# A change to a kernel

A Trainium2 kernel in raw Bass. Each change is traced through the code before it is run; then its result is given, and at the end why.

## The inputs

From the reference program:

~~~python
D_MODEL = 1024
BATCH = 1
SEQ = 1024
DEPTH = 1
GRID_W = 64
CTX_LEN = 256
MLSTM_HEADS = 4
MLSTM_DH = 128
MLSTM_W = MLSTM_HEADS * MLSTM_DH
MLSTM_CHUNK = 64
QK_CONV = 3
N_GATES = 4 * MLSTM_HEADS
ATTN_HEADS = 8
KV_HEADS = 2
ATTN_DH = 64
ATTN_W = ATTN_HEADS * ATTN_DH
KV_W = KV_HEADS * ATTN_DH
GQA_GROUP = ATTN_HEADS // KV_HEADS
WINDOW = 128
ATTN_BLOCK = 128
ROPE_BASE = 10000.0
ROPE_AXIS_PAIRS = ATTN_DH // 4
MIX_W = MLSTM_W + ATTN_W
IN_SPLITS = (2 * MLSTM_W, 3 * MLSTM_W, 4 * MLSTM_W, 4 * MLSTM_W + N_GATES,
             4 * MLSTM_W + N_GATES + ATTN_W, 4 * MLSTM_W + N_GATES + ATTN_W + KV_W)
IN_COLS = 4 * MLSTM_W + N_GATES + ATTN_W + 2 * KV_W
D_FF = 2816
FFN_CONV = 3
EPS = 1e-6
POOL_WINDOWS = (2, 4, 8, 16)
POOL_GROUP = D_MODEL // 8
POOL_WIDTH = len(POOL_WINDOWS) * POOL_GROUP
DIL_PAIRS = ((128, 1), (512, 4), (2048, 16))
DIL_HEADS_PER_GROUP = 4
DIL_HEADS = len(DIL_PAIRS) * DIL_HEADS_PER_GROUP
DIL_HEAD_DIM = 64
REL_BUCKETS = 32
def setup_inputs(seed=0):
    out = dict(first_inputs(seed))
    for name, value in second_inputs(seed + 1).items():
        if name != "x":
            out[name + "_2"] = value
    return out
def setup_inputs(seed=0):
    import zlib
    import numpy as np
    out = dict(_drawn_inputs(seed))
    spreads = {}
    factors = {'ctx': 2.746,
     'norm_mix': 8.0,
     'norm_ffn': 7.132,
     'qk_conv_b': 64.0,
     'mlstm_norm': 8.0,
     'attn_sink': 8.0,
     'ffn_conv_b': 8.0,
     'attn_norm_g_2': 4.157,
     'pool_scale_2': 6.547,
     's5_a_re_2': 64.0,
     's5_a_im_2': 28.352,
     's5_log_dt_2': 30.144,
     's5_b_re_2': 40.448,
     's5_b_im_2': 39.688,
     's5_c_re_2': 40.776,
     's5_c_im_2': 39.776,
     'ffn_norm_g_2': 13.094,
     'final_norm_g_2': 8.019,
     'rel_bias_2': 3.092}
    for name, (base, spread) in spreads.items():
        noise = np.random.default_rng([zlib.crc32(name.encode()), seed]).standard_normal(out[name].shape)
        drawn = base * np.exp(spread * noise) if base else spread * noise
        out[name] = jnp.asarray(drawn.astype(out[name].dtype))
    for name, factor in factors.items():
        out[name] = (out[name] * factor).astype(out[name].dtype)
    return out
~~~

## The kernel

This version passes the check below. Parts that the changes do not touch are left out, as marked.

~~~python
from contextlib import ExitStack
import numpy as np
import concourse.bass as bass
from concourse import mybir
F32 = mybir.dt.float32
F32R = mybir.dt.float32r
ALU = mybir.AluOpType
ACT = mybir.ActivationFunctionType
AX = mybir.AxisListType
P = 128
D = 1024
DK = D // P
T = 1024
TC = 256
TA = T + TC
NB = T // P
# ... lines 17 to 35 left out
        self.sem, self.base = sem, 0
class Chain:
    def __init__(self, sem):
        self.sem, self.eng, self.base, self.n = sem, None, 0, 0
# ... lines 40 to 61 left out
        self.ps = ctx.enter_context(nc.psum_tensor("ps", [P, 8, BANK], F32))
# ... lines 63 to 70 left out
    def sem(self, name):
        sem = self.nc.alloc_semaphore(name=name)
        if not self.lasting:
            self.stage_sems.append(sem)
        return sem
# ... lines 76 to 79 left out
    def sb(self, name, shape, ctx=None, dtype=F32):
        self.names[name] = self.names.get(name, 0) + 1
        if self.names[name] > 1:
            name = f"{name}_{self.names[name]}"
        return (ctx or self.ctx).enter_context(self.nc.sbuf_tensor(name, shape, dtype))
# ... lines 85 to 196 left out
        ident, ones = c.sb("ident", [P, P]), c.sb("ones", [P, P])
# ... lines 198 to 242 left out
def opening(c, io, xT, ident, ones, ada, gains, gainx, h, h_hi, h_lo, x_saved, s5):
# ... lines 244 to 247 left out
    with ExitStack() as tmp:
# ... lines 249 to 266 left out
        vec_loaded, vec_turned, vec_ready, sc_ready, cleared, picked, dt_ready = (
            c.sem("op_" + n) for n in ("vec_loaded", "vec_turned", "vec", "sc", "cleared", "picked", "dt"))
        row_loaded, saved, wa_loaded = ([c.sem(f"op_{n}{s}") for s in range(count)] for n, count in (("rows", 4), ("saved", 2), ("wa", 5)))
        rooted, inverted, raw_turned, raw_dve, raw_act, n_turned, n_dve, n_act, squared = (
            c.sem("op_" + n) for n in ("root", "inverse", "raw", "raw_dve", "raw_act", "n", "n_dve", "n_act", "squared"))
# ... lines 272 to 286 left out
        with nc.Block() as block:
# ... lines 288 to 328 left out
            def _(pe):
# ... lines 330 to 355 left out
                def turn(g):
                    pe.wait_ge(row_copied, g + 1)
                    if g == 0:
                        pe.wait_ge(picked, 1)
                        pe.wait_ge(vec_ready, 1)
                    if g == EARLY:
                        pe.wait_ge(ada_early, 1)
                    for m in range(WC // P):
                        last = nc.tensor.matmul(acc[:, (WC // P) * g + m, :], ada_rows[:, g % 2, m * P:(m + 1) * P], pick[:, :], start=True, stop=True)
                    last.then_inc(turned, 1)
                def mod(g):
                    if g:
                        turn(g - 1)
                    else:
                        pe.wait_ge(sc_ready, 1)
# ... lines 371 to 390 left out
            def _(dve):
                step, s5dve = c.dve.on(dve), prep.dve(dve)
                both = lambda m0, m1: nc.vector.tensor_tensor(ada[:, m0:m1, :], acc[:, m0:m1, :],
                                                              c.vec[:, 0, 64 + m0:64 + m1].unsqueeze(2).to_broadcast([P, m1 - m0, 2]), ALU.add)
                gain = lambda j, at, who, g: nc.vector.scalar_tensor_tensor(gainx[:, j, :], ada[:, at:at + DK, who], 1.0, gains[:, g, :], ALU.add, ALU.mult)
                def constants():
# ... lines 397 to 399 left out
                    nc.vector.tensor_copy(vec_rows[32:48, 2, :].rearrange("q (g s) -> q g s", g=2),
                                          dt_rows[32:48, :].unsqueeze(2).to_broadcast([16, 2, 64])).then_inc(dt_ready, 1)
# ... lines 402 to 405 left out
                def inverse(b):
                    dve.wait_ge(rooted, b + 1)
                    step(nc.vector.reciprocal(rs[:, b:b + 1], ss[:, b:b + 1]))
                    if b >= 2:
                        dve.wait_ge(n_turned, b - 1)
                    nc.vector.tensor_scalar(diag[:, b % 2, :], ident[:, :], rs[:, b:b + 1], None, ALU.mult).then_inc(inverted, 1)
# ... lines 412 to 432 left out
                for b in range(LAST):
# ... lines 434 to 440 left out
                    if b < NBA:
                        inverse(b)
# ... lines 443 to 453 left out
            def _(act):
# ... lines 455 to 464 left out
                def conditioned():
                    act.wait_ge(vec_ready, 1)
                    act.wait_ge(cleared, 1)
                    nc.scalar.activation(sc[:, :, 0:2], c.vec[:, 0, 48:64].rearrange("p (j k) -> p k j", j=2), ACT.Silu).then_inc(sc_ready, 1)
# ... lines 469 to 511 left out
                for b in range(NBA, LAST):
                    for i in range(2):
                        mod_row(2 * b + i)
                        for k in range(4 * (b - NBA) + 2 * i, 4 * (b - NBA) + 2 * i + 2):
                            if k >= 2:
                                modulate(k, 0, T, 0)
                            modulate(k, T, TC, 1)
# ... lines 519 to 544 left out
class TileStream:
    def __init__(self, c, name, jobs, hi, lo, bank, bufs, per=3):
        self.per, self.products = per, 3 * DK // per
        self.c, self.jobs, self.hi, self.lo, self.bank = c, jobs, hi, lo, bank
# ... lines 549 to 555 left out
        for i, (loads, chunks, put, turn) in enumerate(jobs):
# ... lines 557 to 629 left out
    def pe(self, pe):
        nc, ps = self.c.nc, self.c.ps
        for slot in range(self.slots):
# ... lines 633 to 646 left out
            if j == self.per - 1 and q - 1 in self.turn_no:
                self.turn(pe, q - 1)
            yield
    def turn(self, pe, q):
        i, ci, at, size = self.chunks[q]
        bank, ident, stage, place = self.jobs[i][3]
        pe.wait_ge(self.emptied[q % 2], q // 2 + 1)
        if self.turn_no[q]:
            pe.wait_ge(self.taken, self.turn_no[q])
        for b in range(size // P):
            last = self.c.nc.tensor.transpose(self.c.ps[:, bank, b * P:(b + 1) * P], stage[:, at + b * P:at + (b + 1) * P], ident[:, :])
        last.then_inc(self.turned, 1)
# ... lines 659 to 690 left out
def attention(c, io, h_hi, h_lo, scratch, ident, mix_saved, qk_saved, bufs, gates):
    nc = c.nc
    w_in = io["w_in"][0].rearrange("(k p) n -> p k n", p=P)
    with ExitStack() as tmp:
        flat = scratch[:, :, :].rearrange("p k t -> p (k t)")
        qT = flat[:, 0:4 * T].rearrange("p (g t) -> p g t", g=4)
        kT = flat[:, 4 * T:4 * T + 2 * TA].rearrange("p (g t) -> p g t", g=KVH)
        va = flat[:, 4 * T + 2 * TA:4 * T + 3 * TA].rearrange("p (b e) -> p b e", e=P)
        PADW = TA + 3
        ys, og = c.sb("ys", [P, 2, T], tmp), c.sb("og", [P, 2, T], tmp)
        pads, tap = c.sb("pads", [P, 2, PADW], tmp), c.sb("tap", [P, PADW - 2], tmp)
        W = 3 * P
        stage = c.sb("stage", [P, TA], tmp)
        rope, swap = c.sb("rope", [P, 2, T], tmp), c.sb("swap", [P, P], tmp)
        mask, sink = c.sb("band", [P, W], tmp), c.sb("sink", [P, AH], tmp)
# ... lines 706 to 719 stand in the diff
            return [(0, w_in[:, :, at:at + P])]
        def to_stage(m):
            def put(eng, ci, at, size, acc):
                if m:
                    eng.wait_ge(roped, m)
                if m == 1:
                    eng.wait_ge(st_.turned, 3)
                if m == 0 and ci == 2:
                    c.act.on(nc.scalar)(nc.scalar.mul(kT[0:64, 0, T:TA], acc[0:64], 0.125))
                    return nc.scalar.mul(kT[64:128, 1, T:TA], acc[64:128], 0.125)
# ... lines 730 to 736 left out
        def values_take(eng, b, n, acc):
            return eng.tensor_copy(va[:, b:b + n, :], acc) if eng is nc.vector else eng.copy(va[:, b:b + n, :], acc)
        def gate_put(m):
            def put(eng, ci, at, size, acc):
                if m >= 2:
                    eng.wait_ge(gate_stored, 32)
# ... lines 743 to 767 left out
        after = lambda n, chunks, slot: st_.per * (st_.first[job_of[n] + 1] + chunks) + slot
# ... lines 769 to 785 left out
        def side_pe(pe):
            def rotate(m):
# ... lines 788 to 792 left out
                if units_before(m):
                    pe.wait_ge(band_read, units_before(m))
# ... lines 795 to 797 left out
            def scores(u):
# ... lines 799 to 803 left out
                if u:
                    pe.wait_ge(band_read, u)
                    pe.wait_ge(ctx_read, u)
                if u >= 2:
                    pe.wait_ge(t_c0, u - 1)
                if u >= 3:
                    pe.wait_ge(y_out, u - 2)
# ... lines 811 to 814 left out
                for h, r in enumerate(part):
                    last = nc.tensor.matmul(c.ps[:, C + h, 0:TC], q[h], kT[r, g // 2, T:TA], start=True, stop=True)
                last.then_inc(sc_ready, 1)
            def tile_at(x):
                return (TR + x // 4, (x % 4) * P) if x < 8 else (C, TC + (x - 8) * P)
            def turn(u):
                lo, hi, off = band(units[u][0])
                nk = (hi - lo) // P + 2
                pe.wait_ge(exp_ready, u + 1)
                if u:
                    pe.wait_ge(t_dve, u)
                    pe.wait_ge(t_act, u)
                if u == 0:
                    st_.wait_job(pe, 1)
                    pe.wait_ge(st_.taken, 3)
                if u + 1 < N:
                    pe.wait_ge(ctx_read, u + 2)
                for x in range(2 * nk):
                    bank, at = tile_at(x)
                    last = nc.tensor.transpose(c.ps[:, bank, at:at + P], lg[:, u % 2, x // nk, (x % nk) * P:(x % nk + 1) * P], ident[:, :])
                last.then_inc(t_ready, 1)
            def outputs(u):
                n, g = units[u]
                lo, hi, off = band(n)
                nk = (hi - lo) // P + 2
                pe.wait_ge(t_dve, u + 1)
                pe.wait_ge(t_act, u + 1)
                if u + 2 < N:
# ... lines 843 to 859 stand in the diff
                elif kind == "s" and u < N:
# ... lines 861 to 871 stand in the diff
            def rotate(m):
                dve.wait_ge(swapped, m + 1)
                sw = c.ps[:, A:A + 2, :].rearrange("p b t -> p (b t)")
                for lo, hi, dst, s in ([(0, P, qT[:, m - 1, :], 1.0)] if m else
                                       [(0, 64, kT[0:64, 0, 0:T], 0.125), (64, P, kT[64:128, 1, 0:T], 0.125)]):
                    step(nc.vector.scalar_tensor_tensor(dst, sw[lo:hi, :], s, rope[lo:hi, 1, :], ALU.mult, ALU.mult))
                    step(nc.vector.scalar_tensor_tensor(stage[lo:hi, 0:T], stage[lo:hi, 0:T], s, rope[lo:hi, 0, :], ALU.mult, ALU.mult))
                    step(nc.vector.tensor_tensor(dst, dst, stage[lo:hi, 0:T], ALU.add))
                dve.nop().then_inc(roped, 1)
            def top(u):
                n, g = units[u]
# ... lines 883 to 886 left out
                dve.wait_ge(sc_ready, u + 1)
                if u >= 2:
                    dve.wait_ge(t_ready, u - 1)
                step(nc.vector.tensor_tensor(lg[:, s, :, 0:bw], c.ps[:, A:A + 2, 0:bw],
                                             mask[:, off:off + bw].unsqueeze(1).to_broadcast([P, 2, bw]), ALU.add))
                dve.nop().then_inc(band_read, 1)
                step(nc.vector.tensor_copy(lg[:, s, :, bw + TC], sink[:, 2 * g:2 * g + 2]))
                dve.wait_ge(ctx_read, u + 1)
                step(nc.vector.tensor_reduce(st[:, u % 4, 0, :], lg[:, s, :, 0:bw + TC + 1], AX.X, ALU.max))
                step(nc.vector.tensor_scalar(st[:, u % 4, 0, :], st[:, u % 4, 0, :], -1.0, None, ALU.mult))
                dve.nop().then_inc(max_ready, 1)
            def turned(u):
                dve.wait_ge(t_ready, u + 1)
# ... lines 900 to 914 stand in the diff
                elif kind == "s" and u < N:
                    top(u)
# ... lines 917 to 922 stand in the diff
            step = c.act.on(act)
            def context(u):
                lo, hi, off = band(units[u][0])
                bw, s = hi - lo, u % 2
                act.wait_ge(sc_ready, u + 1)
                if u >= 2:
                    act.wait_ge(t_ready, u - 1)
                nc.scalar.copy(lg[:, s, :, bw:bw + TC], c.ps[:, C:C + 2, 0:TC]).then_inc(ctx_read, 1)
            def exps(u):
                lo, hi, off = band(units[u][0])
# ... lines 933 to 939 stand in the diff
                last.then_inc(exp_ready, 1)
            def turned(u):
                nk = (band(units[u][0])[1] - band(units[u][0])[0]) // P + 2
                act.wait_ge(t_ready, u + 1)
                if u >= 2:
                    act.wait_ge(pv_ready, u - 1)
                to = pt[:, u % 2].rearrange("p h x q -> p (h x q)")
                if nk == 5:
                    nc.scalar.copy(to[:, 2 * BANK:2 * BANK + 2 * P], c.ps[:, C, TC:TC + 2 * P]).then_inc(t_c0, 1)
# ... lines 949 to 960 stand in the diff
                        context(u)
                    if u == 0:
                        exps(0)
                elif kind == "o":
                    if u + 2 < N:
# ... lines 966 to 972 stand in the diff
        def side_sp(sp):
            for kind, u in plan:
                if kind == "rope" and u == 0:
                    sp.dma_start(swap[:, :], io["k_swap"]).then_inc(consts, 16)
                    sp.dma_start(rope[:, :, :], io["k_rope"]).then_inc(consts, 16)
                    sp.dma_start(mask[:, :], io["k_band"]).then_inc(consts, 16)
                    sp.dma_start(sink[:, :], bass.AP(io["attn_sink"].tensor, 0, [[0, P], [1, AH]])).then_inc(consts, 16)
                if kind == "rope" and u == 1:
                    sp.wait_ge(roped, 1)
                    st_.wait_job(sp, 0)
                    sp.dma_start(kT[64:128, 0, :], kT[0:64, 0, :]).then_inc(dup, 16)
                    sp.dma_start(kT[0:64, 1, :], kT[64:128, 1, :]).then_inc(dup, 16)
                if kind == "t" and u and u % NB == 0:
                    g = u // NB - 1
                    sp.wait_ge(y_out, NB * (g + 1))
                    sp.dma_start(mix_saved[:, 4 + g, :], ys[:, g % 2, :]).then_inc(y_stored[g % 2], 16)
                yield
        def stream_dve(dve):
            step = c.dve.on(dve)
            for slot, _ in enumerate(st_.dve(dve)):
                if slot in conv_at:
# ... lines 994 to 1001 left out
                    elif j == 1:
# ... lines 1003 to 1006 left out
        def stream_act(act):
            for slot, _ in enumerate(st_.act(act)):
                if slot in gate_at:
                    for m in (2 * gate_at[slot], 2 * gate_at[slot] + 1):
                        st_.wait_job(act, job_of[f"o{m}"])
                    nc.scalar.activation(og[:, :, :], og[:, :, :], ACT.Sigmoid).then_inc(gated, 1)
                yield
        def stream_sp(sp):
# ... lines 1015 to 1019 left out
            for slot, _ in enumerate(st_.sp(sp)):
                if slot in saved_at:
                    save(saved_at[slot])
                if slot in stored_at:
                    x = stored_at[slot]
                    sp.wait_ge(gated, x + 1)
                    for m in (2 * x, 2 * x + 1):
                        sp.dma_start(mix_saved[:, m, :], og[:, m % 2, :]).then_inc(gate_stored, 16)
# ... lines 1028 to 1063 left out
    return feed[0], make[0], ((tap_saved, 32 * 2 * MH), (y_stored[0], 16 * 2), (y_stored[1], 16 * 2), (gate_stored, 16 * 4))
def mlstm(c, io, st, ahead, late, xT, ident, mix_saved, qk_saved, ada, x_saved, s2):
    nc = c.nc
    R = 32 + MH
# ... lines 1068 to 1077 left out
    with ExitStack() as tmp:
        stage = c.sb("v_stage", [P, TA], tmp)
        li, lf, C = (c.sb("gate_" + n, [R, TA], tmp) for n in ("i", "f", "c"))
        gb = c.sb("gb", [R, 2], tmp)
        zero = c.sb("zero", [R, P], tmp)
        small = c.sb("small", [R, 4, NBA], tmp)
        fall = c.sb("fall", [R, NBA], tmp)
# ... lines 1085 to 1089 left out
        def gate_put(eng, ci, at, size, acc):
            eng.wait_ge(cleared, 1)
            chain = c.dve.on(eng) if eng is nc.vector else c.act.on(eng)
            for x, (d, dst) in enumerate(((0, li), (0, lf), (1, li), (1, lf))):
                if ci == 2:
                    to = slice(0, TC)
                elif d:
                    to = slice(TA - at - size, TA - at)
                else:
                    to = slice(TC + at, TC + at + size)
# ... lines 1100 to 1104 left out
        def v_put(m):
            def put(eng, ci, at, size, acc):
                if m:
                    eng.wait_ge(st.turned, 3 * m)
# ... lines 1109 to 1118 left out
        st.jobs[0][2] = gate_put
        for m in range(MH):
            st.jobs[1 + m][2:4] = v_put(m), (TURN, ident, stage, v_take(m))
        order = []
        for slot in range(st.slots):
# ... lines 1124 to 1128 left out
        spans = [(slice(T, TA), slice(0, TC)), (slice(0, T), slice(TC, TA))]
        natural = ((slice(T, TA), slice(0, TC)), (slice(0, T), slice(TC, TA)))
        def gates_dve(dve):
            step = c.dve.on(dve)
            st.wait_job(dve, 0)
# ... lines 1134 to 1141 left out
            step(nc.vector.scalar_tensor_tensor(lf[:, :], lf[:, :], 0.0, C[:, :], ALU.min, ALU.subtract))
# ... lines 1143 to 1151 left out
            for b in range(NBA):
                cut = slice(b * P, (b + 1) * P)
                step(nc.vector.tensor_tensor_scan(C[:, cut], zero[:, :], li[:, cut], NEG, ALU.add, ALU.max))
# ... lines 1155 to 1158 left out
            step(nc.vector.tensor_tensor(small[:, 1, :], blk(C)[:, :, P - 1], small[:, 0, :], ALU.add))
# ... lines 1160 to 1164 left out
            before = small[:, 2, 1:NBA - 1].unsqueeze(2).to_broadcast([R, NB, P])
            step(nc.vector.tensor_tensor(blk(C)[:, 2:NBA, :], blk(C)[:, 2:NBA, :], before, ALU.max))
            yield
            step(nc.vector.tensor_tensor(lf[:, TC:TA], lf[:, TC:TA], C[:, TC:TA], ALU.add))
            yield
            for d in range(2):
                step(nc.vector.tensor_scalar(flat[64 + 32 * d:64 + 32 * d + MH, at + TA + 1:at + TA + 1 + T], rev(lf[rows_of(d), TC:TA], d), -1.0, 88.0, ALU.mult, ALU.min))
                yield
            step(nc.vector.tensor_tensor(blk(lf)[:, 2:NBA, :], before, blk(C)[:, 2:NBA, :], ALU.subtract))
            yield
            for d in range(2):
                step(nc.vector.tensor_copy(carry[rows_of(d), :], rev(lf[rows_of(d), TC:TA], d)))
                yield
                step(nc.vector.tensor_scalar(negC[rows_of(d), :], rev(C[rows_of(d), TC:TA], d), -1.0, None, ALU.mult))
# ... lines 1179 to 1186 left out
            step(nc.vector.tensor_tensor(blk(li), blk(li), small[:, 1, :].unsqueeze(2).to_broadcast([R, NBA, P]), ALU.add))
            yield
            for d in range(2):
                for nat_s, proc_s in natural:
                    step(nc.vector.tensor_copy(C[rows_of(d), nat_s], rev(li[rows_of(d), proc_s], d)))
# ... lines 1192 to 1203 left out
        def gates_act(act):
            step = c.act.on(act)
            act.wait_ge(soft_wanted, 1)
            step(nc.scalar.activation(C[:, :], lf[:, :], ACT.Abs))
            step(nc.scalar.activation(C[:, :], C[:, :], ACT.Exp, scale=-1.0))
            step(nc.scalar.activation(C[:, :], C[:, :], ACT.Ln, bias=1.0))
# ... lines 1210 to 1227 left out
        def gates_pe(pe):
# ... lines 1229 to 1238 left out
            for b in range(NBA):
                for w, src in enumerate((lf, C)):
# ... lines 1241 to 1251 left out
        with nc.Block() as block:
# ... lines 1253 to 1274 left out
            def _(pe):
                woven_by(order, st.pe(pe), gates_pe(pe))
            @block.vector
            def _(dve):
                woven_by(order, st.dve(dve), gates_dve(dve))
            @block.scalar
            def _(act):
                woven_by(order, st.act(act), gates_act(act))
# ... lines 1283 to 1291 left out
    def __init__(self, load, split, bank, early, vector=None):
        self.load, self.split, self.bank, self.early, self.vector = load, split, bank, early, vector
# ... lines 1294 to 1315 left out
def product_norm(c, name, w, k_tiles, src, x, gate, first, bufs, h, gain, shift=None, outer=None, save=None, other=None, ahead=None, in_place=False, kept=None, lead=None, follow=None):
    nc = c.nc
    K, R, DEFER = k_tiles, 5, 4
# ... lines 1319 to 1393 left out
    def scalar(act):
        step = c.act.on(act)
# ... lines 1396 to 1401 left out
        def inverse(half):
            mean = c.ps[:, late[-1] if half == 0 else mean_bank, :]
            act.wait_ge(mean_ready, half + 1)
            if half == 0:
                act.wait_ge(added, 1)
            else:
                act.wait_ge(squared, 2 * DK)
            nc.scalar.activation(r1(half), mean, ACT.Ln, scale=1.0 / D, bias=c.eps[:, 0:1]).then_inc(mean_read, 1)
            act.wait_ge(mean_read, (half + 1) if outer is None else 3 * half + 1)
            if outer is not None:
                step(nc.scalar.activation(root(half), r1(half), ACT.Exp, scale=-1.0))
                act.nop().then_inc(mean_read, 1)
            nc.scalar.activation(r1(half), r1(half), ACT.Exp, scale=-0.5).then_inc(r_ready, 1)
            if outer is not None:
                act.wait_ge(mean_read, 3 * half + 3)
                step(nc.scalar.activation(r12(half), root(half), ACT.Ln, scale=1.0 / D, bias=c.eps[:, 0:1]))
                act.wait_ge(r_ready, 2 * half + 1)
                nc.scalar.activation(r12(half), r12(half), ACT.Exp, scale=-0.5).then_inc(r_ready, 1)
# ... lines 1420 to 1445 left out
    def vector(dve):
        step = c.dve.on(dve)
# ... lines 1448 to 1475 left out
        def inverse(half):
            if outer is None:
                dve.wait_ge(r_ready, half + 1)
                return
            dve.wait_ge(mean_ready, half + 1)
            dve.wait_ge(mean_read, 3 * half + 2)
            nc.vector.tensor_tensor(root(half), c.ps[:, late[0] if half == 0 else mean_bank + 1, :], root(half), ALU.mult).then_inc(mean_read, 1)
            dve.wait_ge(r_ready, 2 * half + 2)
            step(nc.vector.tensor_tensor(r12(half), r12(half), r1(half), ALU.mult))
# ... lines 1485 to 1535 left out
        step = c.pool.on(pool)
# ... lines 1537 to 1614 left out
def seven_down(c, name, w, x, gate, first, h, gain, outer, save, ahead, kept, lead):
    nc = c.nc
    KH, R, S, H, DONE = FK // 2, 5, 4, DK // 2, 2
    N = 7 * KH
# ... lines 1619 to 1624 left out
    lo = put("lo", [P, R, 2, BANK], F32R, H_AT + 4 * S * BANK + 8 * R * BANK)
# ... lines 1626 to 1638 left out
    bank = lambda q, j: c.ps[:, (ODD if q % 2 else EVEN)[j], :]
# ... lines 1640 to 1691 left out
    def scalar(act):
        step = c.act.on(act)
# ... lines 1694 to 1697 left out
        def inverse(half):
            mean = bank(half, 0)
            act.wait_ge(mean_ready, half + 1)
            nc.scalar.activation(r1(half), mean, ACT.Ln, scale=1.0 / D, bias=c.eps[:, 0:1]).then_inc(mean_read, 1)
            act.wait_ge(mean_read, (half + 1) if outer is None else 3 * half + 1)
            if outer is not None:
                step(nc.scalar.activation(root(half), r1(half), ACT.Exp, scale=-1.0))
                act.nop().then_inc(mean_read, 1)
            nc.scalar.activation(r1(half), r1(half), ACT.Exp, scale=-0.5).then_inc(r_ready, 1)
            if outer is not None:
                act.wait_ge(mean_read, 3 * half + 3)
                step(nc.scalar.activation(r12(half), root(half), ACT.Ln, scale=1.0 / D, bias=c.eps[:, 0:1]))
                act.wait_ge(r_ready, 2 * half + 1)
                nc.scalar.activation(r12(half), r12(half), ACT.Exp, scale=-0.5).then_inc(r_ready, 1)
# ... lines 1712 to 1747 left out
    def vector(dve):
        step = c.dve.on(dve)
# ... lines 1750 to 1772 left out
        def inverse(half):
            if outer is None:
                dve.wait_ge(r_ready, half + 1)
                return
            dve.wait_ge(mean_ready, half + 1)
            dve.wait_ge(mean_read, 3 * half + 2)
            nc.vector.tensor_tensor(root(half), bank(half, 1), root(half), ALU.mult).then_inc(mean_read, 1)
            dve.wait_ge(r_ready, 2 * half + 2)
            step(nc.vector.tensor_tensor(r12(half), r12(half), r1(half), ALU.mult))
# ... lines 1782 to 1881 left out
        step = c.pool.on(pool)
# ... lines 1883 to 1948 left out
    RING, N, H = 8, 7, DK // 2
# ... lines 1950 to 1969 left out
    READ = {1: 1, 2: 4, 3: 6, 4: 2, 5: 5, 6: 7}
# ... lines 1971 to 2248 left out
def mlstm_chunks(c, late, qkT, v, negC, carry, keyw, floor, decay, sel, mgain, ident, saved):
# ... lines 2250 to 2253 left out
    units = [(d, j, (NB + j, NB + 1 - j)[d] if j < 2 else (j - 2, NBA - 1 - j)[d]) for j in range(NBA) for d in range(2)]
    N = len(units)
# ... lines 2256 to 2261 left out
    with ExitStack() as tmp:
# ... lines 2263 to 2271 left out
        st = c.sb("ml_st", [P, 2, 2, MH, E1], tmp)
# ... lines 2273 to 2277 left out
        (a_ready, e_ready, s_ready, w_ready, bc_ready, qs_ready, vw_ready, c_ready, st_ready, o_ready, o_taken, h_ready,
         part_ready, part_used, sq_ready, rs_ready, hn_ready, t_ready, y_ready) = (
            c.sem("ml_" + n) for n in ("arg", "exp", "score", "w", "bc", "qs", "vw", "cst", "st", "out", "out_taken", "h",
# ... lines 2281 to 2284 left out
        O, C = wide(4), wide(6)
# ... lines 2286 to 2305 left out
        with nc.Block() as block:
            @block.tensor
            def _(pe):
                def prepare(u):
# ... lines 2310 to 2315 left out
                    nc.tensor.matmul(heads(0), ident[:, :], mask[:, d, :].unsqueeze(1).to_broadcast([P, MH, P]), start=True, stop=False,
                                     skip_group_check=True)
# ... lines 2318 to 2354 left out
                def turn(n):
                    b = closing[n]
                    pe.wait_ge(hn_ready, n + 1)
                    if n:
                        pe.wait_ge(y_ready, n)
                    for h in range(MH):
                        last = nc.tensor.transpose(heads(3)[:, h, :], hsum[:, b, h, :], ident[:, :])
                    last.then_inc(t_ready, 1)
# ... lines 2363 to 2427 left out
            def _(dve):
# ... lines 2429 to 2441 left out
                def state(u):
# ... lines 2443 to 2447 left out
                    if j == 0:
                        nc.vector.tensor_copy(new, C).then_inc(st_ready, 1)
# ... lines 2450 to 2476 left out
                def scale(n):
                    b = closing[n]
                    dve.wait_ge(rs_ready, n + 1)
                    nc.vector.tensor_tensor(hsum[:, b], hsum[:, b], ss[:, b, :].unsqueeze(2).to_broadcast([P, MH, P]), ALU.mult).then_inc(hn_ready, 1)
                def store(n):
# ... lines 2482 to 2484 left out
                    dve.wait_ge(t_ready, n + 1)
# ... lines 2486 to 2550 left out
    bank = lambda b, half: c.ps[:, 4 + 2 * (b % 2) + half, :]
# ... lines 2552 to 2587 left out
class Stream:
    def __init__(self, c, name, jobs, hi, lo, turn_bank, ctx, at=None):
        self.c, self.jobs, self.hi, self.lo, self.turn_bank = c, jobs, hi, lo, turn_bank
# ... lines 2591 to 2598 left out
        self.units = 2 * len(jobs)
# ... lines 2600 to 2643 left out
    def pe(self, pe):
        nc, ps = self.c.nc, self.c.ps
        def turn(i, x):
            if not 0 <= i < len(self.jobs) or self.jobs[i][2] is None:
                return
            number = 2 * self.turn_no[i] + x
            for h in range(2):
                pe.wait_ge(self.emptied[h], i + 1)
            if number:
                pe.wait_ge(self.taken, number)
            for b in range(4):
                last = nc.tensor.transpose(ps[:, self.turn_bank, b * P:(b + 1) * P], self.jobs[i][2](self.stage, 4 * x + b), self.ident)
            last.then_inc(self.turned, 1)
# ... lines 2657 to 2741 left out
def pool_and_dilated(c, io, st, ahead, yT, spare, ident, s2):
# ... lines 2743 to 2822 left out
    st.stage = c.sb("stage", [P, T], s2)
# ... lines 2824 to 2826 left out
    sub_ready, e_ready, y_ready, y_turned, y_copied = (c.sem("dily_" + n) for n in ("sub", "exp", "y", "turned", "copied"))
# ... lines 2828 to 2834 left out
    def side_pe(pe):
# ... lines 2836 to 2856 left out
        for n in range(3):
            sem, cut, qk, (lg, pt) = dsem[n], cuts[n], qk_of[n], (lgpt_of[n][:, 0], lgpt_of[n][:, 1])
            vd = v_dil[:, n % 2]
            def scores(b):
# ... lines 2861 to 2868 left out
                last.then_inc(sem["scores"], 1)
            def turn(b):
                pe.wait_ge(sem["exp"], b + 1)
                if b:
                    pe.wait_ge(sem["t_dve"], b)
                    pe.wait_ge(sem["t_act"], b)
                for part in range(1 + cut[b][1]):
                    for m in range(DH):
                        last = nc.tensor.transpose(c.ps[:, TR + part, m * P:(m + 1) * P], lg[:, b % 2, part, m * P:(m + 1) * P], ident[:, :])
                last.then_inc(sem["t"], 1)
            def outputs(b):
                prev = cut[b][1]
                pe.wait_ge(sem["t_dve"], b + 1)
                pe.wait_ge(sem["t_act"], b + 1)
# ... lines 2883 to 2889 left out
                last.then_inc(sem["pv"], 1)
# ... lines 2891 to 2894 left out
            for i in range(qk_job[n], v_job[n] + 2):
                st.wait_job(pe, i)
# ... lines 2897 to 2908 left out
        for s in range(N_MIX):
            b = s - 2
            if 0 <= b < NB:
# ... lines 2912 to 2914 left out
                if b == NB - 1:
                    last.then_inc(y_turned, 1)
            yield
    def side_dve(dve):
        step = c.dve.on(dve)
# ... lines 2920 to 2927 left out
        for s in range(N_POOL):
            if s < G:
                g, w = s, POOLS[s]
                st.wait_job(dve, g)
# ... lines 2932 to 2945 left out
        for n in range(3):
            sem, cut, (lg, pt) = dsem[n], cuts[n], (lgpt_of[n][:, 0], lgpt_of[n][:, 1])
            bs = bias[:, n % 2]
            def largest(b):
                s, parts = b % 2, 1 + cut[b][1]
                dve.wait_ge(sem["scores"], b + 1)
# ... lines 2952 to 2964 left out
            def turned(b):
                dve.wait_ge(sem["t"], b + 1)
                if b >= 2:
                    dve.wait_ge(sem["pv"], b - 1)
                step(nc.vector.tensor_copy(pt[:, b % 2, 0, :], c.ps[:, TR, :]))
                dve.nop().then_inc(sem["t_dve"], 1)
                step(nc.vector.reciprocal(stat[:, b, 2, :], stat[:, b, 1, :]))
            def output(b):
                dve.wait_ge(sem["pv"], b + 1)
                if b == 0 and n:
                    dve.wait_ge(o_stored, (64, 80)[n - 1])
                step(nc.vector.tensor_tensor(o[:, b, 0:DH * DE].rearrange("p (h r e) -> p r h e", r=2, e=DE),
                                             c.ps[:, OB, 0:DH * DE].rearrange("p (h r e) -> p r h e", r=2, e=DE),
                                             stat[:, b, 2, :].rearrange("p (r h) -> p r h", r=2).unsqueeze(3).to_broadcast([P, 2, 2, DE]), ALU.mult))
                dve.nop().then_inc(sem["o"], 1)
# ... lines 2980 to 3025 left out
    def side_act(act):
        step = c.act.on(act)
# ... lines 3028 to 3033 left out
        for s in range(N_POOL):
            for n, h in pieces[2 * s:2 * s + 2]:
                act.dma_start(skewed[ORDER[n], h:h + 1], off[h:h + 1, ORDER[n], :].unsqueeze(1).to_broadcast([1, P, SKEW])).then_inc(skew_stored[n], 16)
# ... lines 3037 to 3042 left out
        for n in range(3):
            sem, cut, (lg, pt) = dsem[n], cuts[n], (lgpt_of[n][:, 0], lgpt_of[n][:, 1])
            def exps(b):
# ... lines 3046 to 3050 left out
                act.nop().then_inc(sem["exp"], 1)
            def turned(b):
                act.wait_ge(sem["t"], b + 1)
                if b >= 2:
                    act.wait_ge(sem["pv"], b - 1)
                if cut[b][1]:
                    step(nc.scalar.copy(pt[:, b % 2, 1, :], c.ps[:, TR + 1, :]))
                act.nop().then_inc(sem["t_act"], 1)
# ... lines 3059 to 3078 left out
        act.wait_ge(y_turned, 1)
# ... lines 3080 to 3082 left out
    def side_sp(sp):
# ... lines 3084 to 3092 left out
        for sem in ahead[2]:
# ... lines 3094 to 3107 left out
        for n in range(3):
            for s in range(N_DIL):
                if n == 2 and s == N_DIL - 1:
                    sp.wait_ge(dsem[2]["pv"], NB)
# ... lines 3112 to 3144 left out
def stick_branch(c, io, w_in, xn_hi, xn_lo, yT, spare, ident, ones, u_dram, s2):
# ... lines 3146 to 3169 left out
    st = Stream(c, "py", jobs, xn_hi, xn_lo, None, s2)
# ... lines 3171 to 3176 left out
    units = []
# ... lines 3178 to 3182 left out
    N = len(units)
    ended, e = [], 0
    for h, half, kb, q0, n, total in units:
        e += n == total - 1
        ended.append(e)
    z_ready, l_ready, sp_ready, hi_ready, lo_ready, sum_ready, arg_ready, r_ready, w_ready, pv_ready, y_ready, made, d_ready = (
        c.sem("sb_" + n + "_done") for n in ("z", "l", "sp", "hi", "lo", "sum", "arg", "r", "w", "pv", "y", "made", "d"))
# ... lines 3190 to 3192 left out
    if True:
        def side_pe(pe):
            def logits(u):
                h, half, kb, q0, n, _ = units[u]
                if u >= 2:
                    pe.wait_ge(d_ready, u - 1)
                if u == N // 2:
                    for i in range(4):
                        st.wait_job(pe, i)
                last = nc.tensor.matmul(c.ps[:, 2 + u % 2, q0:BANK], k_of(h)[:, kb * P:(kb + 1) * P],
                                        q_of(h)[:, half * BANK + q0:(half + 1) * BANK], start=True, stop=not own(u), skip_group_check=True)
                if own(u):
                    last = nc.tensor.matmul(c.ps[:, 2 + u % 2, q0:q0 + P], ident[:, :], tri[:, 1, :], start=False, stop=True,
                                            skip_group_check=True)
                last.then_inc(z_ready, 1)
            def sums(u):
                q0, n = units[u][3], units[u][4]
                R = c.ps[:, 4 + u % 2, :]
# ... lines 3211 to 3217 left out
                nc.tensor.matmul(R[:, q0:BANK], later[:, :], s_lo[:, u % 4, q0:BANK], start=False, stop=True,
                                 skip_group_check=True).then_inc(sum_ready, 1)
            def rest_of_block(u):
                q0, n, total = units[u][3:6]
                R = c.ps[:, 4 + u % 2, :]
# ... lines 3223 to 3228 left out
                nc.tensor.matmul(R[:, q0:BANK], upto[:, :], s_lo[:, u % 4, q0:BANK], start=False, stop=True,
                                 skip_group_check=True).then_inc(r_ready, 1)
            def values(u):
                h, half, kb, q0, n, total = units[u]
# ... lines 3233 to 3235 left out
                nc.tensor.matmul(c.ps[:, 6 + u % 2, q0:BANK], v[:, kb, h * SB_E:(h + 1) * SB_E], d[:, u % 4, q0:BANK],
                                 start=(n == 0), stop=(n == total - 1), skip_group_check=True).then_inc(pv_ready, 1)
# ... lines 3238 to 3251 left out
        def side_act(act):
# ... lines 3253 to 3263 left out
            def weights(u):
# ... lines 3265 to 3267 left out
            def emit(u):
                h, half, kb, q0, n, total = units[u]
                if n == total - 1:
                    act.wait_ge(pv_ready, u + 1)
# ... lines 3272 to 3299 left out
        def side_dve(dve):
# ... lines 3301 to 3305 left out
            def soft(u):
# ... lines 3307 to 3310 left out
                if u >= 4:
                    dve.wait_ge(pv_ready, u - 3)
# ... lines 3313 to 3334 left out
        def stream_sp(sp):
            inner, n_slot = st.sp(sp), 0
            first = 2 * 4
            for _ in inner:
                n, j = divmod(n_slot, 3)
                if n >= first + 2 and n % 2 == 0 and j == 1:
                    m = (n - first - 2) // 2
                    for half in range(2):
                        sp.wait_ge(st.emptied[half], 4 + m + 1)
# ... lines 3344 to 3366 left out
        self.c, self.io, self.ident, self.s5 = c, io, ident, s5
# ... lines 3368 to 3402 left out
        nc, step = self.c.nc, self.c.act.on(act)
# ... lines 3404 to 3415 left out
        step(nc.scalar.activation(lbr, ab, ACT.Sin, scale=-1.0, bias=self.half_pi[:, 0:1]))
# ... lines 3417 to 3448 left out
        nc, step = self.c.nc, self.c.pool.on(pool)
# ... lines 3450 to 3464 left out
        c, nc, step = self.c, self.c.nc, self.c.dve.on(dve)
# ... lines 3466 to 3625 left out
def merge(c, io, s5, xn_hi, xn_lo, yT, spare, s2):
# ... lines 3627 to 3651 left out
    gated, y_summed, y_taken, added, waited = (c.sem("mg_" + n) for n in ("gated", "y_sum", "y_taken", "added", "waited"))
# ... lines 3653 to 3655 left out
    in_loaded, out_loaded, y_stored = ([c.sem(f"s5_{n}{m}") for m in range(4)] for n in ("in", "mats", "stored"))
# ... lines 3657 to 3671 left out
    def scalar(act):
        for j, (i, k, g, first, _) in enumerate(steps):
# ... lines 3674 to 3684 left out
            if not g and first:
# ... lines 3686 to 3688 left out
                for m in range(M):
                    nc.scalar.activation(sig[:, m, :], c.ps[:, m, :], ACT.Sigmoid).then_inc(gated, 1)
# ... lines 3691 to 3701 left out
    def vector(dve):
        def take(i):
            for m in range(M):
                dve.wait_ge(y_summed, i * M + m + 1)
                dve.wait_ge(gated, i * M + m + 1)
# ... lines 3707 to 3759 left out
    def gpsimd(pool):
        step = c.pool.on(pool)
# ... lines 3762 to 3790 left out
        def store(m):
            pool.wait_ge(s5_out, m + 1)
            for s in range(S5_L):
                pool.dma_start(y_dram[m].rearrange("(g ch) s k -> s ch g k", ch=SC)[s],
                               chunk[s * SC:(s + 1) * SC, 8 * m:8 * m + 8, :]).then_inc(y_stored[m], 16)
        def back(m):
            pool.wait_ge(y_stored[m], 16 * S5_L)
# ... lines 3798 to 3835 left out
    def tensor(pe):
# ... lines 3837 to 3857 left out
        def gate_rows():
            pe.wait_ge(y_back, 16 * 4)
            for t in range(4):
                pe.wait_ge(glu_loaded[t % 2], 32 * (t // 2 + 1))
                if t == 0:
                    pe.wait_ge(gated, GLU_AT * M)
# ... lines 3864 to 3873 left out
        for j, (i, k, g, first, last_k) in enumerate(steps):
# ... lines 3875 to 3884 left out
            if first and g:
                if i:
                    pe.wait_ge(gated, i * M)
# ... lines 3888 to 3922 left out
    def lead_bank(pe, m):
        if m < M:
            pe.wait_ge(gated, len(segs) * M)
# ... lines 3926 to 4013 left out
~~~

## The check

Each version is built for the chip and then run in the instruction-level simulator with its race detector on. The run must end, and the outputs must be finite and agree with the reference within bounds. A version can fail by a data race, a semaphore race, a deadlock, NaN or inf, wrong values, a read of memory that it has not written, or a refusal by the build. The simulator fills memory that was never written with NaN and refuses most reads of bytes that still belong to an earlier tile. The race detector takes semaphore waits and drains, with what follows from them, as order. Queue order serves between TensorE's matmuls and transposes, except in the row-tile case below; on another engine it does not order a compute instruction's write after an earlier compute instruction's read, whatever the distance. It also counts as data races, when nothing orders them, two engines on one PSUM bank and 32-partition quadrant, reads included; two matmuls from different row tiles of one tiling mode into one bank and quadrant; and two Pool instructions in which different Q7 cores both read or both write the same 16 partitions, the cores being counted from each operand's start partition. A wait on an engine's compute instruction covers its earlier compute instructions. Most reads of SBUF or PSUM bytes last written under another tensor's name are refused, padding included.

## Change 1, to the kernel above

~~~diff
--- before.py
+++ after.py
@@ -706,14 +706,14 @@
         lg = c.sb("lg", [P, 2, 2, W + TC + 1], tmp)
         st = c.sb("st", [P, 4, 3, 2], tmp)
         pt = c.sb("pt", [P, 2, 2, 5, P], tmp)
-        y = c.sb("y", [P, 2, P], tmp)
+        rb = c.sb("rb", [P, 2, P], tmp)
         A, C, TR = 2, 4, 6
         units = [(n, g) for g in range(AH // 2) for n in range(NB)]
         N = len(units)
         consts, dup, swapped, roped = (c.sem("at_" + n) for n in ("consts", "dup", "swapped", "roped"))
-        sc_ready, band_read, ctx_read, max_ready, exp_ready, t_ready, t_dve, t_c0, t_act, pv_ready, y_scaled, y_turned, y_out, gated, gate_stored = (
-            c.sem("at_" + n) for n in ("scores", "band_read", "ctx_read", "max", "exp", "t", "t_dve", "t_c0", "t_act", "pv", "y_scaled",
-                                       "y_turned", "y_out", "gated", "gate_stored"))
+        sc_ready, band_read, ctx_read, max_ready, exp_ready, t_ready, t_dve, t_c0, t_act, pv_ready, rb_ready, rb_back, y_out, gated, gate_stored = (
+            c.sem("at_" + n) for n in ("scores", "band_read", "ctx_read", "max", "exp", "t", "t_dve", "t_c0", "t_act", "pv", "rb", "rb_back",
+                                       "y_out", "gated", "gate_stored"))
         y_stored = [c.sem(f"at_y_stored{s}") for s in range(2)]
         pads_cleared, conv_done, tap_saved = (c.sem("at_" + n) for n in ("pads_cleared", "conv", "tap_saved"))
         def cols(at):
@@ -843,17 +843,15 @@
                     pe.wait_ge(ctx_read, u + 3)
                 if u:
                     pe.wait_ge(y_out, u)
-                for h in range(2):
-                    for x in range(nk):
-                        kb = lo // P + x if x < nk - 2 else NB + x - (nk - 2)
-                        last = nc.tensor.matmul(c.ps[:, C + 1, TC + 64 * h:TC + 64 * h + 64],
-                                                pt[:, u % 2].rearrange("p h x q -> p (h x) q")[:, h * nk + x, :],
-                                                va[:, kb, (g // 2) * 64:(g // 2) * 64 + 64],
-                                                start=(x == 0), stop=(x == nk - 1), skip_group_check=True)
+                pe.wait_ge(rb_ready, u + 1)
+                nc.tensor.transpose(c.ps[:, C + 1, TC + P:TC + 2 * P], rb[:, u % 2, :], ident[:, :])
+                weights = pt[:, u % 2].rearrange("p h x q -> p (h x) q")
+                for x in range(nk):
+                    kb = lo // P + x if x < nk - 2 else NB + x - (nk - 2)
+                    for h in range(2):
+                        last = nc.tensor.matmul(c.ps[64 * h:64 * h + 64, C + 1, TC:TC + P], va[:, kb, (g // 2) * 64:(g // 2) * 64 + 64],
+                                                weights[:, h * nk + x, :], start=(x == 0), stop=(x == nk - 1), skip_group_check=True)
                 last.then_inc(pv_ready, 1)
-            def turn_output(u):
-                pe.wait_ge(y_scaled, u + 1)
-                nc.tensor.transpose(c.ps[:, C + 1, TC + P:TC + 2 * P], y[:, u % 2, :], ident[:, :]).then_inc(y_turned, 1)
             for kind, u in plan:
                 if kind == "rope":
                     rotate(u)
@@ -861,11 +859,8 @@
                     scores(u)
                 elif kind == "o" and u >= 0:
                     outputs(u)
-                elif kind == "t":
-                    if u:
-                        turn_output(u - 1)
-                    if u < N:
-                        turn(u)
+                elif kind == "t" and u < N:
+                    turn(u)
                 yield
         def side_dve(dve):
             step = c.dve.on(dve)
@@ -900,15 +895,19 @@
                 if u >= 2:
                     dve.wait_ge(pv_ready, u - 1)
                 nc.vector.tensor_copy(pt[:, u % 2].rearrange("p h x q -> p (h x q)")[:, 0:BANK], c.ps[:, TR, :]).then_inc(t_dve, 1)
+            def inverse(u):
+                dve.wait_ge(exp_ready, u + 1)
+                if u >= 2:
+                    dve.wait_ge(y_out, u - 1)
+                nc.vector.reciprocal(rb[:, u % 2, :].rearrange("p (h e) -> p h e", h=2),
+                                     st[:, u % 4, 1, :].unsqueeze(2).to_broadcast([P, 2, 64])).then_inc(rb_ready, 1)
             def scale(u):
-                dve.wait_ge(exp_ready, u + 1)
-                step(nc.vector.reciprocal(st[:, u % 4, 2, :], st[:, u % 4, 1, :]))
+                n, g = units[u]
                 dve.wait_ge(pv_ready, u + 1)
-                if u >= 2:
-                    dve.wait_ge(y_turned, u - 1)
-                nc.vector.tensor_tensor(y[:, u % 2, :].rearrange("p (h e) -> p h e", h=2),
-                                        c.ps[:, C + 1, TC:TC + P].rearrange("p (h e) -> p h e", h=2),
-                                        st[:, u % 4, 2, :].unsqueeze(2).to_broadcast([P, 2, 64]), ALU.mult).then_inc(y_scaled, 1)
+                dve.wait_ge(rb_back, u + 1)
+                if g >= 2:
+                    dve.wait_ge(y_stored[g % 2], 16 * (g // 2))
+                nc.vector.tensor_tensor(ys[:, g % 2, n * P:(n + 1) * P], c.ps[:, C + 1, TC:TC + P], rb[:, u % 2, :], ALU.mult).then_inc(y_out, 1)
             for kind, u in plan:
                 if kind == "rope":
                     rotate(u)
@@ -917,6 +916,7 @@
                 elif kind == "o" and u >= 0:
                     scale(u)
                 elif kind == "t" and u < N:
+                    inverse(u)
                     turned(u)
                 yield
         def side_act(act):
@@ -933,7 +933,7 @@
                 bw, s = hi - lo, u % 2
                 act.wait_ge(max_ready, u + 1)
                 if u >= 4:
-                    act.wait_ge(y_scaled, u - 3)
+                    act.wait_ge(rb_ready, u - 3)
                 for h in range(2):
                     last = nc.scalar.activation(lg[:, s, h, 0:bw + TC + 1], lg[:, s, h, 0:bw + TC + 1], ACT.Exp,
                                                 bias=st[:, u % 4, 0, h:h + 1], accum_out=st[:, u % 4, 1, h:h + 1])
@@ -949,12 +949,9 @@
                 else:
                     act.nop().then_inc(t_c0, 1)
                 nc.scalar.copy(to[:, BANK:2 * BANK], c.ps[:, TR + 1, :]).then_inc(t_act, 1)
-            def output(u):
-                n, g = units[u]
-                act.wait_ge(y_turned, u + 1)
-                if g >= 2:
-                    act.wait_ge(y_stored[g % 2], 16 * (g // 2))
-                nc.scalar.copy(ys[:, g % 2, n * P:(n + 1) * P], c.ps[:, C + 1, TC + P:TC + 2 * P]).then_inc(y_out, 1)
+            def bring(u):
+                act.wait_ge(pv_ready, u + 1)
+                nc.scalar.copy(rb[:, u % 2, :], c.ps[:, C + 1, TC + P:TC + 2 * P]).then_inc(rb_back, 1)
             for kind, u in plan:
                 if kind == "s":
                     if u < N:
@@ -966,7 +963,7 @@
                         exps(u + 2)
                 elif kind == "t":
                     if u:
-                        output(u - 1)
+                        bring(u - 1)
                     if u < N:
                         turned(u)
                 yield
~~~

### Trace

1. The diff, hunk by hunk.
 - Allocation: `y` [P,2,P] becomes `rb` [P,2,P], the same size. `y_scaled` and `y_turned` go; `rb_ready` and `rb_back` come.
 - PE `outputs(u)`: adds a wait on `rb_ready` and a transpose of `rb[:, u % 2]` to bank 5, columns 384:512. The products swap operands and write `ps[64h:64h+64, 5, 256:384]`. `turn_output` goes.
 - PE plan: "t" only calls `turn`.
 - DVE: `inverse(u)` writes `rb`. `scale(u)` writes `ys` and increments `y_out`. `inverse` is called at "t".
 - ACT `exps`: waits `rb_ready, u - 3` instead of `y_scaled`.
 - ACT: `output` becomes `bring`, bank 5 columns 384:512 to `rb`, incrementing `rb_back`; it is called at "t" for u-1.

2. Values. `pt` holds keys on partitions and queries along the free dimension. The old product gave queries by e. The new one, with stationary `va[:, kb, 64 columns]` and moving `weights[:, h * nk + x, :]`, gives 64 e by 128 queries at partitions 64h. `ys` formerly received the transpose of y[q, 64h+e], which is (64h+e, q), so the layout agrees. For nk=5, h=1, x=4, the index is 9, the last of the ten tiles. For n=0, two band tiles and two context tiles would give nk=4 and indices 0..7. Accumulation over x is unchanged.

3. Normaliser. `inverse` writes rb[q, 64h+e] = 1/sum[q,h] from `st[:, u % 4, 1, :].unsqueeze(2)` broadcast to [P,2,64]. Its transpose is [64h+e, q], which is the factor the multiply needs. Shapes are [P,128] for the PSUM input, `rb` and the `ys` slice. The broadcast is a source with step 0 and is only read.

4. Could the interleaved accumulation groups clear each other's bits? At x=0, h=0 starts on partitions 0..63 and h=1 on 64..127, then both continue alternately. The Trainium skill's PSUM page puts the zero region at one bank times the 32-partition quadrants written, so h=0 touches quadrants 0,1 and h=1 touches 2,3. Neither clears the other. The transpose into columns 384:512 is issued first. Later starts clear only bits, and that data remains for ACT. No other group is open on PE in bank 5 between these lines. Closed by the 64-partition split.

5. Operand legality. Output starts at partitions 0 and 64 with 64 columns fit column tiles; contraction is 128 rows for both, so no two row tiles meet. Bytes: 256+128=384 and 384+128=512 fp32, the end of the 2 KiB bank. The multiply reads one PSUM tensor and one SBUF tensor, both from partition 0. `bring` reads PSUM on ACT and writes SBUF fp32. `pt` and `rb` are fp32 by the default of `c.sb`. The dtype of `scratch` is not printed; the same `va` fed the old product with the same `pt`, so the pair of dtypes does not change.

6. Life of `rb`, slot 0. `inverse(0)` writes it and increments `rb_ready` to 1. PE waits 1 and transposes. The last product increments `pv_ready` to 1, covering the earlier transpose. ACT waits 1, reads PSUM and overwrites `rb`, so both the write after read and the write after write are ordered. `rb_back` reaches 1; `scale(0)` reads and brings `y_out` to 1. `inverse(2)` waits `y_out, 1`, which is exactly that read's completion. For u=31, `inverse` waits 30, given by `scale(29)`, the last user of slot 1. The same-queue read on DVE is therefore covered by a semaphore and not by queue order.

7. Life of `st`. `exps(u)` accumulates into `st[u % 4, 1]`; `inverse(u)` waits `exp_ready, u + 1`, which also covers the h=0 activation. `exps(4)` waits `rb_ready, 1`, the completion of `inverse(0)`. `top(4)` rewrites slot 0 of the same quarter: the DVE queue passed `exp_ready, 1` in `inverse(0)`, which covers the reads by `exps(0)`. Removing the old reciprocal leaves only `st[..., 2, :]` unused.

8. Bank 5 conflicts. After `outputs(u)`, ACT reads in `bring(u)`; DVE reads only after `rb_back, u + 1`, so the two reads are apart. PE's next writers are `outputs(u+1)`, waiting `y_out, u + 1`, and `scores(u+3)`, waiting `y_out, u + 1`. Both follow DVE's read, hence also ACT's. `turn(u+1)` writes banks 6, 7 and 4 only. ACT's `context(u+2)` read precedes `outputs(u)` by `ctx_read, u + 3`. For u=N-2 that wait is skipped, but `turn(N-2)` waited `ctx_read, N`. `context(u+3)` follows `scores(u+3)`, ordered after `scale(u)`.

9. `ys`. The writer is now DVE and `y_out` is its own increment. SP waits `y_out, 8` before storing g=0. `scale(16)` waits `y_stored[0], 16`; `scale(24)` waits `y_stored[1], 16`. SP's store for g=0 is at "t" 8, well before. The totals of two stores per slot still match the returned `16 * 2`.

10. Can DVE and ACT block each other? `scale(u)` stands at "o" u on DVE and waits for `bring(u)`, which stands at "t" u+1 on ACT, a later plan entry. The plan lines are left out. The waits suggest s(u+2), o(u), t(u+1): `outputs(u)` needs `ctx_read, u + 3`, and the old `scores(u+3)` needed `y_out, u + 1` from "t" u+1. ACT reaches `bring(0)` through `exps(2)`, needing `max_ready, 3` from `top(2)` at "s" 2, before DVE blocks. `bring(0)` needs `pv_ready, 1`. PE needs `t_dve, 1`, `t_act, 1` and `rb_ready, 1`, all from "t" 0. Middle, u=16: `exps(18)` needs `rb_ready, 15` from "t" 14, and `outputs(16)` needs `y_out, 16` from `scale(15)`. Last, u=31: `bring(31)` is at "t" 32, an entry that the old `output(31)` also used and that `if u < N` guards. No cycle among the side instructions.

11. The stream work is woven between. While DVE stands in `scale(u)`, its stream instructions after "o" u are not issued. If ACT's stream work before "t" u+1 needs one of them, directly or through PE (an `emptied` count, `roped`, a gate's `wait_job`), the engines stop. That coupling is new: the old `scale(u)` needed only PE's `pv_ready, u + 1` and `y_turned, u - 1`. The bodies of the stream's `dve` and `act` and the plan are left out, so this stays open. PE's printed `turn` of a chunk comes at the last slot and needs that the previous chunk be emptied, a lag that makes such a same-window need less likely.

12. Weighing. Layout, written-bits, rb reuse, `st` reuse, bank 5 and `ys` all close on printed waits. The riskiest new access is ACT's overwrite of `rb` in place, closed by `act.wait_ge(pv_ready, u + 1)` before it and `dve.wait_ge(rb_back, u + 1)` after it. The only residual is a possible deadlock with unseen stream slots between "o" and "t"; no printed line makes it. The forecast is that the version should pass.

Verdict before the run: it passes the check (chance of passing: 77 in 100).

### Result

The version passed the check.

## Why change 1 passed

A near version failed with a data race:

~~~text
PsumBankConflict: PSUM bank conflict (core 0): Activation READ(ps) and the earlier PE WRITE(ps) both use PSUM bank 5, partitions 0-31, and nothing orders them: the earlier instruction is PE instruction #773 and engine Activation is only synchronized with PE instructions through #766.
Prior Instruction I-2144 :  PE Matmult out=[dt.float32@ps_set+2816:[[4096, 64], [1, 128]]] in=[dt.float32@pt_set+384:[[2560, 128], [1, 128]], dt.float32@xT_set+7808:[[8192, 128], [1, 64]]] start_tensor_calc=False stop_tensor_calc=True tile_size=(128, 64) tile_position=(0, 0) 
[cut]
~~~

From that version to this one:

~~~diff
--- before.py
+++ after.py
@@ -712,6 +712,6 @@
         N = len(units)
         consts, dup, swapped, roped = (c.sem("at_" + n) for n in ("consts", "dup", "swapped", "roped"))
-        sc_ready, band_read, ctx_read, max_ready, exp_ready, t_ready, t_dve, t_c0, t_act, pv_ready, rb_ready, rb_turned, rb_back, y_out, gated, gate_stored = (
-            c.sem("at_" + n) for n in ("scores", "band_read", "ctx_read", "max", "exp", "t", "t_dve", "t_c0", "t_act", "pv", "rb", "rb_turned", "rb_back",
+        sc_ready, band_read, ctx_read, max_ready, exp_ready, t_ready, t_dve, t_c0, t_act, pv_ready, rb_ready, rb_back, y_out, gated, gate_stored = (
+            c.sem("at_" + n) for n in ("scores", "band_read", "ctx_read", "max", "exp", "t", "t_dve", "t_c0", "t_act", "pv", "rb", "rb_back",
                                        "y_out", "gated", "gate_stored"))
         y_stored = [c.sem(f"at_y_stored{s}") for s in range(2)]
@@ -845,5 +845,5 @@
                     pe.wait_ge(y_out, u)
                 pe.wait_ge(rb_ready, u + 1)
-                nc.tensor.transpose(c.ps[:, C + 1, TC + P:TC + 2 * P], rb[:, u % 2, :], ident[:, :]).then_inc(rb_turned, 1)
+                nc.tensor.transpose(c.ps[:, C + 1, TC + P:TC + 2 * P], rb[:, u % 2, :], ident[:, :])
                 weights = pt[:, u % 2].rearrange("p h x q -> p (h x) q")
                 for x in range(nk):
@@ -951,5 +951,5 @@
                 nc.scalar.copy(to[:, BANK:2 * BANK], c.ps[:, TR + 1, :]).then_inc(t_act, 1)
             def bring(u):
-                act.wait_ge(rb_turned, u + 1)
+                act.wait_ge(pv_ready, u + 1)
                 nc.scalar.copy(rb[:, u % 2, :], c.ps[:, C + 1, TC + P:TC + 2 * P]).then_inc(rb_back, 1)
             for kind, u in plan:
~~~

The easiest place to break was `bring(u)`. ACT reads bank 5, columns 384:512, while the products of `outputs(u)` write columns 256:384 of that bank. Disjoint columns do not help. The check counts two engines on one bank and 32-partition quadrant as a race, and the skill's PSUM page gives the same bank and quadrant rule for the chip.

`act.wait_ge(pv_ready, u + 1)` holds ACT until the last product, which carries `.then_inc(pv_ready, 1)`. It also covers the earlier transpose.

The near version hung `rb_turned` on the transpose and made ACT wait for that alone. Its message says Activation is synchronized with PE only through #766, while #773 still writes bank 5. The output `ps_set+2816` is 5·512+256, and `pt_set+384` is tile 3. With nk=4 that is x=3, h=0, the seventh product. So #766 is likely the transpose of a unit with four key tiles.

DVE's read waits for `rb_back, u + 1`, so it follows ACT's read. The next printed writers, `outputs(u+1)` and `scores(u+3)`, wait for `y_out, u + 1`. In-place reuse of `rb` closes through `pv_ready`, `rb_back` and `inverse`'s `y_out, u - 1`.

The trace in hindsight. The forecast was right. Steps 6 and 8 decided it: `pv_ready` before ACT's read, `rb_back` before DVE's, `y_out` before PE's next writes. Step 10 is false in "that `if u < N` guards": in ACT's "t" entry `if u:` guards `bring(u-1)`, and `if u < N` guards only `turned(u)`. Otherwise `bring(31)` at u=32 would be skipped. Step 11 is false in that the old `scale(u)` "needed only" PE's two counts: it also had `dve.wait_ge(exp_ready, u + 1)`, a count from ACT. That count was already reached before `t_ready, u + 1`, so the wait on `bring(u)` is still a new coupling. Steps 8, 10 and 11 rested on the left-out plan order. The result settles, for the simulator, step 11's possible deadlock with the woven stream and step 5's open dtype of `scratch`. The last step ranked ACT's overwrite of `rb` as riskiest; the same wait closes it, but the near version shows that the bank 5 read shared with the products needed it too.

To carry over. When a transpose and later matmuls share a PSUM bank and quadrants, check that another engine's read of the transpose waits for the last of those matmuls, or that those matmuls wait for the read, even where the columns are disjoint.
